# Output projection of the mixing block repacked from nine contraction tiles to eight, with the last diff-attention head spread over spare partitions

A Trainium2 kernel in Tile, reviewed for correctness before it was run.

## The reference

~~~python
import math
import jax, jax.numpy as jnp
from jax import lax
import numpy as np
D_MODEL = 1024
BATCH = 1
SEQ = 128
DEPTH = 2
DEC_BATCH = 1
DEC_SEQ = 256
PAST_LEN = 128
GRID_W = 64
Q_BLOCK = 128
D_FF = 2816
N_MOD = 9
EPS = 1e-6
ROPE_BASE = 10000.0
A_HEADS = 6
A_KV_HEADS = 2
A_HEAD_DIM = 64
B_HEADS = 4
B_KEY_DIM = 32
B_VAL_DIM = 64
B_GATE_RANK = 16
B_GATE_TAU = 16.0
B_CHUNK = 64
C_HEADS = 4
C_QK_DIM = 48
C_VAL_DIM = 2 * C_QK_DIM
A_WIDTH = A_HEADS * A_HEAD_DIM
B_WIDTH = B_HEADS * B_VAL_DIM
C_WIDTH = C_HEADS * C_VAL_DIM
MIX_WIDTH = A_WIDTH + B_WIDTH + C_WIDTH
PROJ_SPLITS = (A_WIDTH, A_KV_HEADS * A_HEAD_DIM, A_KV_HEADS * A_HEAD_DIM,
               B_HEADS * B_KEY_DIM, B_HEADS * B_KEY_DIM, B_WIDTH, 2 * B_GATE_RANK, B_WIDTH,
               2 * C_HEADS * C_QK_DIM, 2 * C_HEADS * C_QK_DIM, C_WIDTH)
PROJ_WIDTH = sum(PROJ_SPLITS)
kernel_name = 'hybrid_dit_prefix_ctx_step'
def rms_norm(x, g):
    xf = x.astype(jnp.float32)
    y = xf * lax.rsqrt(jnp.mean(xf * xf, axis=-1, keepdims=True) + EPS)
    return (y * g.astype(jnp.float32)).astype(x.dtype)
def modulate(x, shift, scale):
    return x * (1 + scale[:, None, :]) + shift[:, None, :]
def swiglu(h, wg, wu, wd):
    return (jax.nn.silu(h @ wg) * (h @ wu)) @ wd
def rope_1d(x, pos):
    m = x.shape[-1] // 2
    freqs = ROPE_BASE ** (-jnp.arange(m, dtype=jnp.float32) / m)
    ang = pos[:, None] * freqs[None, :]
    cs = jnp.cos(ang)[:, None, :].astype(x.dtype)
    sn = jnp.sin(ang)[:, None, :].astype(x.dtype)
    a, b = x[..., :m], x[..., m:]
    return jnp.concatenate([a * cs - b * sn, a * sn + b * cs], axis=-1)
def rope_2d(x, row, col):
    h = x.shape[-1] // 2
    return jnp.concatenate([rope_1d(x[..., :h], row), rope_1d(x[..., h:], col)], axis=-1)
def map_query_blocks(fn, q):
    B, T = q.shape[:2]
    nb = T // Q_BLOCK
    qb = jnp.moveaxis(q.reshape((B, nb, Q_BLOCK) + q.shape[2:]), 1, 0)
    out = jnp.moveaxis(lax.map(fn, qb), 0, 1)
    return out.reshape((B, T) + out.shape[3:])
def gqa_attention(q, k, v):
    scale = A_HEAD_DIM ** -0.5
    def block(qb):
        s = jnp.einsum('bqhgd,bkhd->bhgqk', qb, k).astype(jnp.float32) * scale
        p = jax.nn.softmax(s, axis=-1).astype(v.dtype)
        return jnp.einsum('bhgqk,bkhd->bqhgd', p, v)
    return map_query_blocks(block, q)
def diff_attention(q, k, v, lam):
    scale = C_QK_DIM ** -0.5
    def block(qb):
        s = jnp.einsum('bqhmd,bkhmd->bhmqk', qb, k).astype(jnp.float32) * scale
        p = jax.nn.softmax(s, axis=-1)
        w = (p[:, :, 0] - lam * p[:, :, 1]).astype(v.dtype)
        return jnp.einsum('bhqk,bkhd->bqhd', w, v)
    return map_query_blocks(block, q)
def gla_scan(q, k, v, log_a, s0):
    B, T, H, dk = q.shape
    dv = v.shape[-1]
    n = T // B_CHUNK
    def chunks(x):
        x = x.astype(jnp.float32).reshape(B, n, B_CHUNK, H, x.shape[-1])
        return jnp.transpose(x, (1, 0, 3, 2, 4))
    qc = chunks(q) * (dk ** -0.5)
    kc, vc, lc = chunks(k), chunks(v), chunks(log_a)
    b = jnp.cumsum(lc, axis=3)
    b_last = b[:, :, :, -1:, :]
    mask = jnp.tril(jnp.ones((B_CHUNK, B_CHUNK), dtype=bool))[:, :, None]
    diff = b[..., :, None, :] - b[..., None, :, :]
    decay = jnp.where(mask, jnp.exp(jnp.where(mask, diff, 0.0)), 0.0)
    scores = jnp.einsum('nbhid,nbhjd,nbhijd->nbhij', qc, kc, decay)
    o_intra = jnp.einsum('nbhij,nbhjv->nbhiv', scores, vc)
    q_dec = qc * jnp.exp(b)
    k_dec = kc * jnp.exp(b_last - b)
    a_last = jnp.exp(b_last[:, :, :, 0, :])
    def step(S, xs):
        qd, kd, vv, al = xs
        o = jnp.einsum('bhid,bhdv->bhiv', qd, S)
        S = al[..., None] * S + jnp.einsum('bhjd,bhjv->bhdv', kd, vv)
        return S, o
    s_fin, o_inter = lax.scan(step, s0.astype(jnp.float32), (q_dec, k_dec, vc, a_last))
    o = jnp.transpose(o_intra + o_inter, (1, 0, 3, 2, 4)).reshape(B, T, H, dv)
    return o.astype(v.dtype), s_fin.astype(v.dtype)
def gla_bidir(q, k, v, log_a_f, log_a_b, s0_f, s0_b):
    o_f, s_f = gla_scan(q, k, v, log_a_f, s0_f)
    flip = lambda x: jnp.flip(x, axis=1)
    o_b, s_b = gla_scan(flip(q), flip(k), flip(v), flip(log_a_b), s0_b)
    return o_f + flip(o_b), s_f, s_b
def token_mix(h, lp, lam_init, ctx, pos):
    B, T, _ = h.shape
    offs = [int(o) for o in np.cumsum(PROJ_SPLITS)[:-1]]
    a_q, a_k, a_v, b_q, b_k, b_v, b_g, b_r, c_q, c_k, c_v = jnp.split(h @ lp['w_in'], offs, axis=-1)
    a_q = rms_norm(a_q.reshape(B, T, A_HEADS, A_HEAD_DIM), lp['g_a_q'])
    a_k = rms_norm(a_k.reshape(B, T, A_KV_HEADS, A_HEAD_DIM), lp['g_a_k'])
    a_v = a_v.reshape(B, T, A_KV_HEADS, A_HEAD_DIM)
    c_q = rms_norm(c_q.reshape(B, T, C_HEADS, 2, C_QK_DIM), lp['g_c_q'])
    c_k = rms_norm(c_k.reshape(B, T, C_HEADS, 2, C_QK_DIM), lp['g_c_k'])
    c_v = c_v.reshape(B, T, C_HEADS, C_VAL_DIM)
    b_q = b_q.reshape(B, T, B_HEADS, B_KEY_DIM)
    b_k = b_k.reshape(B, T, B_HEADS, B_KEY_DIM)
    b_v = b_v.reshape(B, T, B_HEADS, B_VAL_DIM)
    z = jnp.einsum('btsr,srk->btsk', b_g.reshape(B, T, 2, B_GATE_RANK), lp['w_gla_up']) + lp['b_gla']
    log_a = (jax.nn.log_sigmoid(z.astype(jnp.float32)) / B_GATE_TAU).reshape(B, T, 2, B_HEADS, B_KEY_DIM)
    if ctx is None:
        keys_a, vals_a, keys_c, vals_c = a_k, a_v, c_k, c_v
        s0 = jnp.zeros((B, 2, B_HEADS, B_KEY_DIM, B_VAL_DIM), jnp.float32)
    else:
        row, col = pos
        ctx_a_k, ctx_a_v, ctx_c_k, ctx_c_v, s0 = ctx
        L = ctx_a_k.shape[1]
        a_q = rope_2d(a_q, row, col)
        keys_a = jnp.concatenate([rope_2d(a_k, row, col), ctx_a_k], axis=1)
        vals_a = jnp.concatenate([a_v, ctx_a_v], axis=1)
        c_q = rope_2d(c_q.reshape(B, T, 2 * C_HEADS, C_QK_DIM), row, col).reshape(B, T, C_HEADS, 2, C_QK_DIM)
        c_k_lat = rope_2d(c_k.reshape(B, T, 2 * C_HEADS, C_QK_DIM), row, col).reshape(B, T, C_HEADS, 2, C_QK_DIM)
        keys_c = jnp.concatenate([c_k_lat, ctx_c_k.reshape(B, L, C_HEADS, 2, C_QK_DIM)], axis=1)
        vals_c = jnp.concatenate([c_v, ctx_c_v], axis=1)
    out_a = gqa_attention(a_q.reshape(B, T, A_KV_HEADS, A_HEADS // A_KV_HEADS, A_HEAD_DIM),
                          keys_a, vals_a).reshape(B, T, A_WIDTH)
    o_b, s_f, s_b = gla_bidir(b_q, b_k, b_v, log_a[:, :, 0], log_a[:, :, 1], s0[:, 0], s0[:, 1])
    out_b = (rms_norm(o_b, lp['g_gla']) * jax.nn.silu(b_r).reshape(B, T, B_HEADS, B_VAL_DIM)).reshape(B, T, B_WIDTH)
    lq1, lk1, lq2, lk2 = lp['lam_c'].astype(jnp.float32)
    lam = jnp.exp(jnp.sum(lq1 * lk1)) - jnp.exp(jnp.sum(lq2 * lk2)) + lam_init
    out_c = diff_attention(c_q, keys_c, vals_c, lam)
    out_c = (rms_norm(out_c, lp['g_c_out']) * (1.0 - lam_init)).reshape(B, T, C_WIDTH)
    out = jnp.concatenate([out_a, out_b, out_c], axis=-1) @ lp['w_out']
    if ctx is None:
        new_ctx = (a_k, a_v, c_k.reshape(B, T, C_HEADS, 2 * C_QK_DIM), c_v, jnp.stack([s_f, s_b], axis=1))
        return out, new_ctx
    return out, None
def adaln(cond, lp):
    return (jax.nn.silu(cond) @ lp['w_ada'] + lp['b_ada']).reshape(cond.shape[0], N_MOD, D_MODEL)
def trunk_layer(x, mod, lp, lam_init, ctx=None, pos=None):
    sh1, sc1, g1, sh2, sc2, g2, sh3, sc3, g3 = (mod[:, i] for i in range(N_MOD))
    h = modulate(rms_norm(x, lp['g_norm'][0]), sh1, sc1)
    x = x + 0.5 * g1[:, None, :] * swiglu(h, lp['w_ffn_gate'][0], lp['w_ffn_up'][0], lp['w_ffn_down'][0])
    h = modulate(rms_norm(x, lp['g_norm'][1]), sh2, sc2)
    mix, new_ctx = token_mix(h, lp, lam_init, ctx, pos)
    x = x + g2[:, None, :] * mix
    h = modulate(rms_norm(x, lp['g_norm'][2]), sh3, sc3)
    x = x + 0.5 * g3[:, None, :] * swiglu(h, lp['w_ffn_gate'][1], lp['w_ffn_up'][1], lp['w_ffn_down'][1])
    return x, new_ctx
def setup_inputs(seed: int = 0) -> dict:
    key = jax.random.key(seed)
    ks = jax.random.split(key, 32)
    nrm = lambda k, shape, s: jax.random.normal(k, shape, jnp.float32) * s
    gain = lambda k, shape: 1.0 + 0.02 * jax.random.normal(k, shape, jnp.float32)
    return {
        'x_prompt': nrm(ks[0], (BATCH, SEQ, D_MODEL), 1.0),
        'x_sample': nrm(ks[1], (DEC_BATCH, DEC_SEQ, D_MODEL), 1.0),
        'c': nrm(ks[2], (DEC_BATCH, D_MODEL), 1.0),
        'cache_a_k': nrm(ks[3], (DEC_BATCH, DEPTH, PAST_LEN, A_KV_HEADS, A_HEAD_DIM), 1.0),
        'cache_a_v': nrm(ks[4], (DEC_BATCH, DEPTH, PAST_LEN, A_KV_HEADS, A_HEAD_DIM), 1.0),
        'cache_c_k': nrm(ks[5], (DEC_BATCH, DEPTH, PAST_LEN, C_HEADS, 2 * C_QK_DIM), 1.0),
        'cache_c_v': nrm(ks[6], (DEC_BATCH, DEPTH, PAST_LEN, C_HEADS, C_VAL_DIM), 1.0),
        'state_gla': nrm(ks[7], (DEC_BATCH, DEPTH, 2, B_HEADS, B_KEY_DIM, B_VAL_DIM), 2.0),
        'c_ctx': nrm(ks[8], (D_MODEL,), 1.0),
        'w_ada': nrm(ks[9], (DEPTH, D_MODEL, N_MOD * D_MODEL), 0.5 * D_MODEL ** -0.5),
        'b_ada': nrm(ks[10], (DEPTH, N_MOD * D_MODEL), 0.02),
        'g_norm': gain(ks[11], (DEPTH, 3, D_MODEL)),
        'w_ffn_gate': nrm(ks[12], (DEPTH, 2, D_MODEL, D_FF), D_MODEL ** -0.5),
        'w_ffn_up': nrm(ks[13], (DEPTH, 2, D_MODEL, D_FF), D_MODEL ** -0.5),
        'w_ffn_down': nrm(ks[14], (DEPTH, 2, D_FF, D_MODEL), D_FF ** -0.5),
        'w_in': nrm(ks[15], (DEPTH, D_MODEL, PROJ_WIDTH), D_MODEL ** -0.5),
        'g_a_q': gain(ks[16], (DEPTH, A_HEAD_DIM)),
        'g_a_k': gain(ks[17], (DEPTH, A_HEAD_DIM)),
        'w_gla_up': nrm(ks[18], (DEPTH, 2, B_GATE_RANK, B_HEADS * B_KEY_DIM), B_GATE_RANK ** -0.5),
        'b_gla': nrm(ks[19], (DEPTH, 2, B_HEADS * B_KEY_DIM), 0.1),
        'g_gla': gain(ks[20], (DEPTH, B_VAL_DIM)),
        'g_c_q': gain(ks[21], (DEPTH, 2, C_QK_DIM)),
        'g_c_k': gain(ks[22], (DEPTH, 2, C_QK_DIM)),
        'lam_c': nrm(ks[23], (DEPTH, 4, C_QK_DIM), 0.1),
        'g_c_out': gain(ks[24], (DEPTH, C_VAL_DIM)),
        'w_out': nrm(ks[25], (DEPTH, MIX_WIDTH, D_MODEL), MIX_WIDTH ** -0.5),
    }
def reference(x_prompt, x_sample, c, cache_a_k, cache_a_v, cache_c_k, cache_c_v, state_gla, c_ctx,
              w_ada, b_ada, g_norm, w_ffn_gate, w_ffn_up, w_ffn_down, w_in, g_a_q, g_a_k,
              w_gla_up, b_gla, g_gla, g_c_q, g_c_k, lam_c, g_c_out, w_out):
    layers = [dict(w_ada=w_ada[l], b_ada=b_ada[l], g_norm=g_norm[l], w_ffn_gate=w_ffn_gate[l],
                   w_ffn_up=w_ffn_up[l], w_ffn_down=w_ffn_down[l], w_in=w_in[l], g_a_q=g_a_q[l],
                   g_a_k=g_a_k[l], w_gla_up=w_gla_up[l], b_gla=b_gla[l], g_gla=g_gla[l],
                   g_c_q=g_c_q[l], g_c_k=g_c_k[l], lam_c=lam_c[l], g_c_out=g_c_out[l], w_out=w_out[l])
              for l in range(DEPTH)]
    lam_inits = [0.8 - 0.6 * math.exp(-0.3 * l) for l in range(DEPTH)]
    y = x_prompt
    ak, av, ck, cv, sg = [], [], [], [], []
    for l in range(DEPTH):
        mod = adaln(c_ctx[None, :], layers[l])
        y, (k_a, v_a, k_c, v_c, s_g) = trunk_layer(y, mod, layers[l], lam_inits[l])
        ak.append(k_a); av.append(v_a); ck.append(k_c); cv.append(v_c); sg.append(s_g)
    y_prompt = y
    T = x_sample.shape[1]
    ROWS = T // GRID_W
    row = jnp.repeat(jnp.arange(ROWS), GRID_W).astype(jnp.float32)
    col = jnp.tile(jnp.arange(GRID_W), ROWS).astype(jnp.float32)
    z = x_sample
    for l in range(DEPTH):
        mod = adaln(c, layers[l])
        ctx = (cache_a_k[:, l], cache_a_v[:, l], cache_c_k[:, l], cache_c_v[:, l], state_gla[:, l])
        z, _ = trunk_layer(z, mod, layers[l], lam_inits[l], ctx, (row, col))
    y_sample = z
    return (y_prompt, y_sample, jnp.stack(ak, axis=1), jnp.stack(av, axis=1), jnp.stack(ck, axis=1),
            jnp.stack(cv, axis=1), jnp.stack(sg, axis=1))
_drawn_inputs = setup_inputs
def setup_inputs(seed=0):
    import zlib
    import numpy as np
    out = dict(_drawn_inputs(seed))
    spreads = {}
    factors = {'cache_a_k': 5.376,
     'cache_a_v': 4.408,
     'state_gla': 3.958,
     'g_a_q': 8.0,
     'g_a_k': 2.896,
     'g_gla': 8.0,
     'g_c_q': 8.0,
     'g_c_k': 3.115,
     'lam_c': 8.0,
     'g_c_out': 8.0}
    for name, (base, spread) in spreads.items():
        noise = np.random.default_rng([zlib.crc32(name.encode()), seed]).standard_normal(out[name].shape)
        drawn = base * np.exp(spread * noise) if base else spread * noise
        out[name] = __import__('jax').numpy.asarray(drawn.astype(out[name].dtype))
    for name, factor in factors.items():
        out[name] = (out[name] * factor).astype(out[name].dtype)
    return out
~~~

## The kernel before

This version passed the check below.

Parts that the change does not touch are left out, as marked.

~~~python
import math
from contextlib import ExitStack
import numpy as np
import concourse.bass as bass
import concourse.tile as tile
from concourse import mybir
F32 = mybir.dt.float32
F32R = mybir.dt.float32r
I32 = mybir.dt.int32
U8 = mybir.dt.uint8
AF = mybir.ActivationFunctionType
ALU = mybir.AluOpType
AX = mybir.AxisListType
PSUM = bass.MemoryType.PSUM
P = 128
D = 1024
KT = 8
SEQ = 128
LAT = 256
T = SEQ + LAT
DEPTH = 2
FF = 2816
MF = FF // P
GRID_W = 64
EPS = 1e-6
LAM_INIT = [0.8 - 0.6 * math.exp(-0.3 * l) for l in range(DEPTH)]
A_PERM = (0, 3, 1, 4, 2, 5)
LEVELS = (64, 32, 16, 8, 4, 2, 1)
TAU = 16.0
DK = 32 ** -0.5
WCOL = 1024
K_ID, K_ONE, K_2I, K_BON, K_MSK = 0, 128, 256, 320, 448
K_CA = K_MSK
K_SA = K_CA + 128
K_CC = K_SA + 128
K_SC = K_CC + 96
K_END = K_SC + 96
S_C, S_BADA, S_GN, S_BG, S_GG, S_GCO = 0, 16, 160, 208, 212, 214
S_GV = 216
S_END = S_GV + 2 * 320
TW = T + 2
NRAW = 5
NADA = 4
NS = 2
N512 = 7
DCH = ((0, 8), (8, 16), (16, 22))
NHP = 18
NPR = 4
NPT = 3
ADA = (((2, 3, 4, 5, 6, 7), 19, 17, 0, 22), ((8, 9, 10, 11, 12), 16, 20, 3, 21), ((13, 14, 15, 16), 8, 20, 3, 21), ((17,), 0, 20, 3, 21))
PMM = (1, 1, 1, 0, 1, 0, 0, 0, 0, 1, 0, 0, 0, 0, 0, 0)
BC = ((0, 1), (1, 1), (2, 1), (0, 2))
SPL = 4
NRM = (0, 1)
HV = (1, 1, 1, 1, 1, 1, 1, 1)
ORDER = (
    ("ha br bq hb bk wq bv lg rq de wk st L0 rk L1 cx wa wv L2 c0 L3 c1 L4 c2 ra L5 L6 n0 s0 c3 n1 p0 ax "
     "s1 go o0 p1 p2 o1 o2").split(),
    ("br ha hb bq bk bv lg L0 wq rq wk de L1 st rk L2 wa cx wv L3 c0 ra L4 c1 c2 L5 c3 n0 L6 p0 ax "
     "go o0 p1 s0 p2 o1 n1 s1 o2").split(),
)
KORD = (
    ("c0 c1 c2 c3 b0 b1 a0 a1 a2").split(),
    ("a0 b0 b1 c0 c1 a1 c2 c3 a2").split(),
)
def build(tc, ins, outs):
    nc = tc.nc
    ctx = ExitStack()
    with ctx:
        _build(ctx, tc, nc, ins, outs)
def _build(ctx, tc, nc, I, O):
    V, S, G, PE = nc.vector, nc.scalar, nc.gpsimd, nc.tensor
    const = ctx.enter_context(tc.tile_pool(name="const", bufs=1))
    xp = ctx.enter_context(tc.tile_pool(name="xp", bufs=1))
    hp = ctx.enter_context(tc.tile_pool(name="hp", bufs=NHP))
    wp = ctx.enter_context(tc.tile_pool(name="wp", bufs=1))
    np_ = ctx.enter_context(tc.tile_pool(name="nrm", bufs=1))
    ps_mm = ctx.enter_context(tc.tile_pool(name="psm", bufs=3, space=PSUM))
    ps_ax = ctx.enter_context(tc.tile_pool(name="psx", bufs=3, space=PSUM))
    ps_ad = ctx.enter_context(tc.tile_pool(name="psa", bufs=1, space=PSUM))
    turn = {"mm": 0, "ax": 0, "own": {"mm": ("both",), "ax": ()}}
    def bank(pool, tag):
        own = turn["own"][tag]
        i = turn[tag] % (3 + len(own))
        turn[tag] += 1
        if i < 3:
            return pool.tile([P, 512], F32, tag=tag, name=tag)
        return ps_ad.tile([P, 512], F32, tag=own[i - 3], name=own[i - 3])
    def mmps():
        return bank(ps_mm, "mm")
    def axps():
        return bank(ps_ax, "ax")
    sp = const.tile([P, S_END], F32, name="sp")
    cc = const.tile([P, 16], F32, name="cc")
    nc.sync.dma_start(out=cc, in_=I["sp"][:, S_C:S_C + 16])
    csil = const.tile([P, KT, 32], F32, name="csil")
    V.memset(csil, 0.0)
    S.activation(out=csil[:, :, 0:2], in_=cc.rearrange("p (k c) -> p k c", c=2), func=AF.Silu)
    cst = const.tile([P, K_END], F32, name="cst")
    msk = const.tile([P, 6, 64], U8, name="msk")
    nlam = const.tile([P, DEPTH], F32, name="nlam")
    x = [xp.tile([P, T], F32, name=f"x{k}") for k in range(KT)]
# ... lines 103 to 106 left out
    def load_consts(i):
        for t, n, c in ((sp, "sp", S_GV), (cst, "cst", K_BON)):
            cols = slice(c, None) if i else slice(0, c)
            nc.sync.dma_start(out=t[:, cols], in_=I[n][:, cols])
    def load_consts2(w):
        mf = w[:, :6 * 64]
# ... lines 113 to 120 left out
        lm = np_.tile([P, 4], F32, tag="lm", name="lm")
# ... lines 122 to 128 left out
    mod = [const.tile([P, KT, 2], F32, name=f"mod{g}") for g in range(18)]
# ... lines 130 to 132 left out
    def ada_q(q, ks, pool):
        if ks[0] == 0:
            ada_state[q] = ps_ad.tile([P, 512], F32, tag="ada", name="ada")[:, :256]
        ps = ada_state[q]
        for i in ks:
            w = pool.tile([P, WCOL], F32, tag="araw", bufs=NADA, name="araw")
# ... lines 139 to 155 left out
    def cond_rows(pool):
        cb = pool.tile([P, 2, WCOL], F32, tag="cb", name="cb")
# ... lines 158 to 160 left out
    def cond_rows_pe(pool):
        cb = pool.tile([P, 2, WCOL], F32, tag="cb", name="cb")
        on = np_.tile([P, P], F32R, tag="rstd", name="on")
# ... lines 164 to 169 left out
        for c in range(2):
            cr.append(wp.tile([P, WCOL], F32, tag="wraw", bufs=NRAW, name="wraw").bitcast(F32R))
# ... lines 172 to 181 left out
    class AdaStream:
# ... lines 183 to 192 left out
        def step(self, left, v):
# ... lines 194 to 196 left out
            self.loaded = []
            while len(self.todo) > left:
                self.load(*self.todo.pop(0))
        def load(self, m, f):
            if self.cb is None:
                self.cb = cond_rows(self.pool)
            w = self.pool.tile([P, WCOL], F32, tag="araw", bufs=NADA, name="araw")
            nc.sync.dma_start(out=w, in_=I["w_adat"][m // 9, m % 9, f])
            self.loaded.append((m, f, w))
        def add(self, m, f, w):
            if f == 0:
                self.acc = self.pool.tile([P, KT, 2], F32, tag="aacc", bufs=2, name="aacc")
            for c in range(2):
                junk = self.pool.tile([P, WCOL], F32, tag="junk", name="junk")
# ... lines 211 to 214 left out
    def ada_end(ms, ps, sb):
        np_ = 64 * len(ms)
        V.tensor_copy(sb[:np_], ps[:np_])
        tp = axps()
# ... lines 219 to 224 left out
    def ada_vec(m, ps, k0, k1):
        l, mm = divmod(m, 9)
        n = mm // 3
        ks, w = slice(k0, k1), k1 - k0
        b = S_BADA + m * KT
        V.tensor_tensor(out=mod[m][:, ks, :], in0=ps,
                        in1=sp[:, b + k0:b + k1][:, :, None].to_broadcast([P, w, 2]), op=ALU.add)
        if mm % 3 == 1:
            if k0 == 0:
                aeff[l, n] = const.tile([P, KT, 2], F32, name=f"ae{l}{n}")
            g = S_GN + (l * 3 + n) * KT
            V.scalar_tensor_tensor(out=aeff[l, n][:, ks, :], in0=mod[m][:, ks, :], scalar=1.0,
                                   in1=sp[:, g + k0:g + k1][:, :, None].to_broadcast([P, w, 2]),
                                   op0=ALU.add, op1=ALU.mult)
        elif mm % 3 == 2:
            if n == 1:
                gate[l, n] = mod[m]
            else:
                if k0 == 0:
                    gate[l, n] = const.tile([P, KT, 2], F32, name=f"gt{l}{n}")
                V.tensor_scalar(out=gate[l, n][:, ks, :], in0=mod[m][:, ks, :], scalar1=0.5, scalar2=None, op0=ALU.mult)
    def shift(l, n):
        return mod[l * 9 + 3 * n]
    def load_split(src, cols=WCOL):
        raw = wp.tile([P, WCOL], F32, tag="wraw", bufs=NRAW, name="wraw")
        di = nc.sync.dma_start(out=raw[:, :cols] if len(src.shape) == 2 else
                               raw[:, :cols].rearrange("p (j c) -> p j c", j=src.shape[1]), in_=src)
        hi = wp.tile([P, WCOL], F32R, tag="whi", bufs=3, name="whi")
        lo = wp.tile([P, WCOL], F32R, tag="wlo", bufs=3, name="wlo")
        S.activation(out=hi[:, :cols], in_=raw[:, :cols], func=AF.Copy)
        vi = V.tensor_tensor(out=lo[:, :cols], in0=raw[:, :cols], in1=hi[:, :cols].bitcast(F32), op=ALU.subtract)
        return hi, lo, vi, di
    def mm3(ps, lh, ll, rh, rl, start, stop):
        PE.matmul(ps, lhsT=lh, rhs=rh, start=start, stop=False)
        PE.matmul(ps, lhsT=lh, rhs=rl, start=False, stop=False)
        return PE.matmul(ps, lhsT=ll, rhs=rh, start=False, stop=stop)
    def warm(ps, n, c=384):
        for _ in range(n):
            PE.matmul(ps[:, c:c + P], lhsT=ones, rhs=ident, start=True, stop=True)
    def newton(pool, ss, n, scale, parts, tag):
        m = pool.tile([P, n], F32, tag=tag + "m", name="nm")[:parts]
        V.tensor_scalar(out=m, in0=ss, scalar1=scale, scalar2=EPS, op0=ALU.mult, op1=ALU.add)
        s = pool.tile([P, n], I32, tag=tag + "s", name="ns")[:parts]
        V.tensor_scalar(out=s, in0=m.bitcast(I32), scalar1=1, scalar2=None, op0=ALU.logical_shift_right)
        y = pool.tile([P, n], F32, tag=tag + "y", bufs=2, name="ny")[:parts]
        V.tensor_scalar(out=y.bitcast(I32), in0=s, scalar1=-1.0, scalar2=float(0x5f3759df), op0=ALU.mult, op1=ALU.add)
        mh = pool.tile([P, n], F32, tag=tag + "h", name="nh")[:parts]
        V.tensor_scalar(out=mh, in0=m, scalar1=-0.5, scalar2=None, op0=ALU.mult)
        for _ in range(3):
            a = pool.tile([P, n], F32, tag=tag + "a", name="na")[:parts]
            V.tensor_tensor(out=a, in0=y, in1=y, op=ALU.mult)
            V.tensor_tensor(out=a, in0=a, in1=mh, op=ALU.mult)
            y2 = pool.tile([P, n], F32, tag=tag + "y", bufs=2, name="ny")[:parts]
            V.scalar_tensor_tensor(out=y2, in0=a, scalar=1.5, in1=y, op0=ALU.add, op1=ALU.mult)
            y = y2
        return y
    def rsq_bcast(pool, srcs, cols, scale, parts, tag, t, r):
        n = len(srcs)
        nb = cols // 32
        for i, s in enumerate(srcs):
            V.transpose(out=t[:, i, :], in_=s)
        y = newton(pool, t.rearrange("p n (a b) -> p (n a) b", b=32)[:, :, 0], n * nb, scale, parts, tag)
        V.transpose(out=r.rearrange("p n (a b) -> p (n a) b", b=32),
                    in_=y[:, :, None].to_broadcast([parts, n * nb, 32]))
        return r
    def ht():
        return np_.tile([P, TW], F32, tag="ht", bufs=4, name="ht")
# ... lines 292 to 298 left out
    def new_acc():
        return np_.tile([P, T], F32, tag="acc", name="acc")
    GRP = ((0, SEQ, 0), (SEQ, T, 1))
    def h_pair(w):
        return [hp.tile([P, TW], F32R, tag="h", name="h")[:, :w] for _ in range(2)]
    def make_u(l, n, k):
        hi, lo = h_pair(TW)
        ae, sh = aeff[l, n][:, k, :], shift(l, n)[:, k, :]
        for a, b, c in GRP:
# ... lines 308 to 314 left out
    def make_rstd(acc, ps=None):
# ... lines 316 to 321 left out
        r = np_.tile([P, T], F32, tag="rstd", name="rstd")
# ... lines 323 to 353 left out
    def bias_cols(ps, scale=1.0, parts=P):
        b = np_.tile([P, 2], F32, tag="bc", bufs=4, name="bc")[:parts]
# ... lines 356 to 371 left out
    def ffn(l, i, us, acc, nxt):
        n = 2 * i
        with tc.tile_pool(name=f"ffn{l}{i}", bufs=1) as fp:
# ... lines 375 to 377 left out
            def weights(m, hf=None):
# ... lines 379 to 381 left out
                return [(w[0][:, 256 * j:256 * j + 256], w[1][:, 256 * j:256 * j + 256], w[2], w[3]) for j in range(2)]
            def gate_up(m, pgu, ws, k0=0, k1=KT, mix=False, mid=None):
                ks = range(k0, k1)
                for k, j in ([(k, j) for k in ks for j in range(2)] if mix else [(k, j) for j in range(2) for k in ks]):
# ... lines 386 to 391 left out
            def swiglu(m, pgu, pi):
                pg, pu = pgu
                s = fp.tile([P, 512], F32, tag="s", bufs=2, name="s")[:, :T]
# ... lines 395 to 398 left out
                u = fp.tile([P, T], F32, tag="u", bufs=2, name="u")
# ... lines 400 to 404 left out
                hi = fp.tile([P, T], F32R, tag="a", bufs=2 * MF, name="ahi")
                S.activation(out=hi, in_=s, func=AF.Copy)
                lo = fp.tile([P, T], F32R, tag="a", bufs=2 * MF, name="alo")
# ... lines 408 to 410 left out
                if (l, i) == (0, 0) and m == 3:
                    sv["w"] = w2 = fp.tile([P, WCOL], F32, tag="araw", bufs=NADA, name="araw")
# ... lines 413 to 484 left out
    def mixing(l, us, acc, nxt):
        turn["own"] = {"mm": ("both",), "ax": ("ada",)}
        r_ = make_rstd(acc)
        with tc.tile_pool(name=f"mix{l}", bufs=1) as mp:
            def mt(shape, tag, bufs=1, dt=F32):
                return mp.tile(shape, dt, tag=tag, bufs=bufs, name=tag)
# ... lines 491 to 514 left out
            sbr = mt([P, 2, T], "sbr")
            def proj_t(i, dst, func, parts=P, scale=1.0):
                w = load_split(I["wit"][l, i])
                ps = mmps()
# ... lines 519 to 565 left out
            def norm_h(a, b):
                for k in range(a, b):
                    hs.append(make_h(l, 1, k, r_))
            def qk_norm(pss, parts, n, d):
                w = n * d
                ss = mt([P, 3, 8], "ss", 2)
# ... lines 572 to 583 left out
                return xs, [y[:, 8 * t:8 * t + 8][:, :, None].to_broadcast([P, n, d]) for t in range(3)]
            def rope(dst, src, n, d, t, ck, sk):
                m = d // 4
                cs = cst[:, ck + t * d:ck + (t + 1) * d]
# ... lines 588 to 607 left out
            def smax_x(ps, n, f=None):
# ... lines 609 to 616 left out
                V.reciprocal(rs, sm)
                if f is not None:
                    V.tensor_scalar(out=rs, in0=rs, scalar1=f, scalar2=None, op0=ALU.mult)
                V.tensor_tensor(out=p, in0=p, in1=rs[:, :, None].to_broadcast([P, n, P]), op=ALU.mult)
                return p
            def to_pt(p, n, dst):
                ps = (mmps if PMM[12] else axps)()
                for i in range(n):
                    pi = PE.transpose(ps[:, i * P:(i + 1) * P], p[:, i, :], ident)
                S.activation(out=dst, in_=ps[:, :n * P].rearrange("p (a b) -> p a b", a=n), func=AF.Copy)
                return pi
            ptx = mt([P, 2, 3, P], "ptx")
            def a_ctx(g):
                r = slice(64 * g, 64 * g + 64)
                ps = (mmps if PMM[11] else axps)()[:, :T].rearrange("p (a b) -> p a b", a=3)
                for i in range(3):
                    PE.matmul(ps[:, i, :], lhsT=qta[r, i, 0:P], rhs=ktx[r, :], start=True, stop=True)
                to_pt(smax_x(ps, 3), 3, ptx[:, g])
            moa = []
            def a_probs(i):
                pts = [mt([P, 3, LAT], "pt", NPT), mt([P, 3, LAT], *(("e", 3) if i else ("pt", NPT)))]
                for t in range(2):
                    pp = [mmps() for _ in range(2)]
                    for g in range(2):
                        r = slice(64 * g, 64 * g + 64)
                        PE.matmul(pp[g][:, :T], lhsT=qta[r, i, (t + 1) * P:(t + 2) * P], rhs=kta[r, :], start=True,
                                  stop=True)
                    for p in pp:
                        warm(p, 1)
                    for g, (p, rs) in enumerate(smax(p[:, :T]) for p in pp):
                        S.activation(out=p, in_=p, func=AF.Copy, scale=rs)
                        to_pt(p.rearrange("p (a b) -> p a b", a=3), 3, pts[g][:, :, t * P:(t + 1) * P])
                return pts
            def a_out(i, pts):
                po = (mmps if PMM[6 + i] else axps)()[:, :T]
                for k in range(4):
                    for g in range(2):
                        r = slice(64 * g, 64 * g + 64)
                        if k == 0:
                            PE.matmul(po[r, 0:P], lhsT=av[:, 0, r], rhs=ptx[:, g, i, :], start=True, stop=True)
                        else:
                            PE.matmul(po[r, P:T], lhsT=av[:, k, r], rhs=pts[g][:, k - 1, :],
                                      start=(k == 1), stop=(k == 3))
                hi = hp.tile([P, TW], F32R, tag="h", name="ohi")[:, :T]
                S.activation(out=hi, in_=po, func=AF.Copy)
                lo = hp.tile([P, TW], F32R, tag="h", name="olo")[:, :T]
                V.tensor_tensor(out=lo, in0=po, in1=hi.bitcast(F32), op=ALU.subtract)
                moa.append((P, hi, lo))
            ptc_ = []
            def c_ctx():
                pr = []
                for m in range(2):
                    r = slice(64 * m, 64 * m + 64)
                    ps = (mmps if PMM[3] else axps)().rearrange("p (a b) -> p a b", a=4)
                    for h in range(4):
                        PE.matmul(ps[:, h, :], lhsT=qtc[r, h, 0:P], rhs=ktc[r, h, T:T + P], start=True, stop=True)
                    pr.append(smax_x(ps, 4, nl if m else None))
                V.tensor_tensor(out=pr[0], in0=pr[0], in1=pr[1], op=ALU.add)
                ptc_.append(mt([P, 2, 3, P], "ptx").rearrange("p a b c -> p (a b) c")[:, 0:4, :])
                to_pt(pr[0], 4, ptc_[0])
            moc = []
            def c_head(h, oc, osq, pss):
                pt = mt([P, 3, LAT], "pt", NPT)
                for t in range(2):
                    pp = [(mmps if PMM[4] else axps)() for _ in range(2)]
                    if h == t == 0:
                        warm(pp[0], 8)
                    for m in range(2):
                        r = slice(64 * m, 64 * m + 64)
                        PE.matmul(pp[m][:, :T], lhsT=qtc[r, h, (t + 1) * P:(t + 2) * P], rhs=ktc[r, h, 0:T],
                                  start=True, stop=True)
                    for p in pp:
                        warm(p, 1)
                    pp = [p[:, :T] for p in pp]
                    (p0, r0), (p1, r1) = map(smax, pp)
                    V.tensor_tensor(out=r1, in0=r1, in1=nl, op=ALU.mult)
                    if NRM[1]:
                        S.activation(out=p1, in_=p1, func=AF.Copy, scale=r1)
                    else:
                        V.tensor_scalar(out=p1, in0=p1, scalar1=r1, scalar2=None, op0=ALU.mult)
                    V.scalar_tensor_tensor(out=p0, in0=p0, scalar=r0, in1=p1, op0=ALU.mult, op1=ALU.add)
                    pi = to_pt(p0.rearrange("p (a b) -> p a b", a=3), 3, pt[:, :, t * P:(t + 1) * P])
                po = (mmps if PMM[5] else axps)()[:96, :T]
                vs = slice(96 * h, 96 * h + 96)
                PE.matmul(po[:, 0:P], lhsT=cv[:, 0, vs], rhs=ptc_[0][:, h, :], start=True, stop=True)
                for k in range(3):
                    PE.matmul(po[:, P:T], lhsT=cv[:, k + 1, vs], rhs=pt[:, k, :], start=(k == 0), stop=(k == 2))
                S.activation(out=osq, in_=po, func=AF.Square)
                S.activation(out=oc, in_=po, func=AF.Copy)
                ps = (mmps if PMM[14] else axps)()[:96, :T]
                PE.matmul(ps, lhsT=ones[:96, :96], rhs=osq, start=True, stop=True)
                pss.append(ps)
            cp = {}
            def c_first(j):
                cp[j] = mt([P, 2, T], "oc", 2)[:96], mt([P, 2, T], "pt", NPT)[:96], []
                c_next(j, 0)
            def c_next(j, i):
                oc, osq, pss = cp[j]
                c_head(2 * j + i, oc[:, i, :], osq[:, i, :], pss)
            def c_norm(j):
                oc, osq, pss = cp[j]
                r = rsq_bcast(mp, pss, T, 1.0 / 96, 96, "c", osq, osq)
                V.scalar_tensor_tensor(out=oc, in0=oc, scalar=gco[:96], in1=r, op0=ALU.mult, op1=ALU.mult)
            def c_split(j):
                oc = cp[j][0]
                for i in range(2):
                    hi = hp.tile([P, TW], F32R, tag="h", name="chi")[:96, :T]
                    S.activation(out=hi, in_=oc[:, i, :], func=AF.Copy)
                    lo = hp.tile([P, TW], F32R, tag="h", name="clo")[:96, :T]
                    V.tensor_tensor(out=lo, in0=oc[:, i, :], in1=hi.bitcast(F32), op=ALU.subtract)
                    moc.append((96, hi, lo))
            bv = mt([P, 3, 256], "bv")
            de = mt([P, 8, P], "de")
            dec = mt([P, 2], "dec")
            st = mt([P, 2, 64], "st")
            def bv_proj():
                for t, ps in enumerate(proj_m("wbv", 288, 2)):
                    S.activation(out=bv[:, t, :], in_=ps[:, 0:256], func=AF.Copy)
                    if t == 0:
                        bt = t512(96).rearrange("p (t c) -> p t c", t=3)
                    S.activation(out=bt[:, t, :], in_=ps[:, 256:288], func=AF.Copy)
                ps = axps()[:32, :T]
                for t in range(3):
                    PE.transpose(ps[:, t * P:(t + 1) * P], bt[:, t, :], ident)
                S.activation(out=bg, in_=ps, func=AF.Copy)
            def decayed():
                dx = mt([P, 2, T], "e", 3).rearrange("p a t -> p (a t)")[:, :512].rearrange("p (a b) -> p a b", a=4)
                S.activation(out=de[:, 0:2, :], in_=c0[:, 1:3, 1:129], func=AF.Exp, scale=it)
                V.tensor_tensor(out=dx[:, 0:2, :], in0=c1[:, 1:3, 128:129].to_broadcast([P, 2, P]),
                                in1=c1[:, 1:3, 0:128], op=ALU.subtract)
                V.tensor_tensor(out=dx[:, 2:4, :], in0=c0[:, 0:2, 128:129].to_broadcast([P, 2, P]),
                                in1=c0[:, 0:2, 1:129], op=ALU.subtract)
                S.activation(out=de[:, 2:6, :], in_=dx, func=AF.Exp, scale=it)
                S.activation(out=de[:, 6, :], in_=c1[:, 0, 0:128], func=AF.Exp, scale=it)
                S.activation(out=de[:, 7, :], in_=c1[:, 2, 0:128], func=AF.Exp, scale=it)
                S.activation(out=dec[:, 0:1], in_=c0[:, 1, 128:129], func=AF.Exp, scale=it)
                S.activation(out=dec[:, 1:2], in_=c1[:, 2, 128:129], func=AF.Exp, scale=it)
                ql = qk[:, 0, SEQ:].rearrange("p (c t) -> p c t", c=2)
                kl = qk[:, 1, :].rearrange("p (c t) -> p c t", c=3)
                V.tensor_tensor(out=de[:, 0:2, :], in0=de[:, 0:2, :], in1=ql, op=ALU.mult)
                V.tensor_tensor(out=de[:, 2:4, :], in0=de[:, 2:4, :], in1=ql, op=ALU.mult)
                V.tensor_tensor(out=de[:, 4:6, :], in0=de[:, 4:6, :], in1=kl[:, 0:2, :], op=ALU.mult)
                V.tensor_tensor(out=de[:, 6, :], in0=de[:, 6, :], in1=kl[:, 0, :], op=ALU.mult)
                V.tensor_tensor(out=de[:, 7, :], in0=de[:, 7, :], in1=kl[:, 2, :], op=ALU.mult)
            def states():
                ps = axps()
                for i in range(4):
                    PE.transpose(ps[:, i * P:(i + 1) * P], de[:, 4 + i, :], ident)
                kdt = mt([P, 2, T], "e", 3).rearrange("p a t -> p (a t)")[:, :512].rearrange("p (a b) -> p a b", a=4)
                S.activation(out=kdt.rearrange("p a b -> p (a b)"), in_=ps, func=AF.Copy)
                ps = axps()
                for i, t in enumerate((0, 1, 0, 2)):
                    for h in range(4):
                        PE.matmul(ps[32 * h:32 * h + 32, i * 64:i * 64 + 64], lhsT=kdt[:, i, 32 * h:32 * h + 32],
                                  rhs=bv[:, t, 64 * h:64 * h + 64], start=True, stop=True)
                ns = t512(128).rearrange("p (a b) -> p a b", a=2)
                V.tensor_copy(ns, ps[:, 0:256].rearrange("p (d s v) -> p d s v", d=2, s=2)[:, :, 0, :])
                nc.sync.dma_start(out=O["nst"][l], in_=ns)
                for d in range(2):
                    V.scalar_tensor_tensor(out=st[:, d, :], in0=s0[:, d, :], scalar=dec[:, d:d + 1],
                                           in1=ps[:, (2 * d + 1) * 64:(2 * d + 2) * 64], op0=ALU.mult, op1=ALU.add)
            sd = [mt([P, 2, 3, 64], f"sd{i}") for i in range(2)]
# ... lines 779 to 796 left out
            def gla_level(li):
# ... lines 798 to 811 left out
                for h in range(4):
                    ps = scores(e[:, 0, :], e[:, 1, :], h, li == 0)
                    i, j = divmod(h, 2)
                    if li == 0:
                        for f in range(2):
                            r = slice(64 * f, 64 * f + 64)
                            S.activation(out=sc[i][r, j, :, 64 * (1 - f):64 * (2 - f)], in_=ps[r], func=AF.Copy)
                    else:
                        V.copy_predicated(out=sd[i][:, j], mask=msk[:, li - 1, None, :].to_broadcast([P, 3, 64]), data=ps)
                    if li == 6 and j == 1:
                        for f in range(2):
                            r = slice(64 * f, 64 * f + 64)
                            G.tensor_copy(sc[i][r, :, :, 64 * f:64 * f + 64], sd[i][r])
            mob = []
            def gla_out():
                ot = mt([P, 2, T], "e", 3)
                for i in range(2):
                    po = [(mmps if PMM[9] else axps)()[64 * j:64 * j + 64, :T] for j in range(2)]
                    for c in range(3):
                        for step in range(3 if c else 1):
                            for j in range(2):
                                h = 2 * i + j
                                r = slice(32 * h, 32 * h + 32)
                                pc = po[j][:, c * P:(c + 1) * P]
                                if step == 0:
                                    PE.matmul(pc, lhsT=bv[:, c, 64 * h:64 * h + 64], rhs=sc[i][:, j, c, :],
                                              start=True, stop=(c == 0))
                                elif step == 1:
                                    PE.matmul(pc, lhsT=s0[r, 0, :] if c == 1 else st[r, 0, :], rhs=de[r, c - 1, :],
                                              start=False, stop=False)
                                else:
                                    PE.matmul(pc, lhsT=st[r, 1, :] if c == 1 else s0[r, 1, :], rhs=de[r, c + 1, :],
                                              start=False, stop=True)
                    for j in range(2):
                        S.activation(out=ot[64 * j:64 * j + 64, i, :], in_=po[j], func=AF.Copy)
                oq = mt([P, 2, T], "e", 3)
                S.activation(out=oq, in_=ot, func=AF.Square)
                pss = []
                for i in range(2):
                    ps = (mmps if PMM[15] else axps)()[:, :T]
                    PE.matmul(ps, lhsT=bones, rhs=oq[:, i, :], start=True, stop=True)
                    pss.append(ps)
                r = rsq_bcast(mp, pss, T, 1.0 / 64, P, "b", oq, mt([P, 2, T], "e", 3))
                V.tensor_tensor(out=ot, in0=ot, in1=r, op=ALU.mult)
                V.scalar_tensor_tensor(out=ot, in0=ot, scalar=sp[:, S_GG + l:S_GG + l + 1], in1=sbr,
                                       op0=ALU.mult, op1=ALU.mult)
                for i in range(2):
                    hi = hp.tile([P, TW], F32R, tag="h", name="bhi")[:, :T]
                    lo = hp.tile([P, TW], F32R, tag="h", name="blo")[:, :T]
                    S.activation(out=hi, in_=ot[:, i, :], func=AF.Copy)
                    V.tensor_tensor(out=lo, in0=ot[:, i, :], in1=hi.bitcast(F32), op=ALU.subtract)
                    mob.append((P, hi, lo))
            def a_proj():
                pa = proj_m("wa", 512, 2)
                sv["a"] = qk_norm(pa, ((0, 6, 64, gq[:, 0:64]), (384, 2, 64, gq[:, 64:128])), 8, 64)
            def a_rope():
                xa, ra = sv["a"]
                for t in range(3):
                    V.tensor_tensor(out=xa[t], in0=xa[t], in1=ra[t], op=ALU.mult)
                    if t:
                        xr = t512()
                        rope(xr.rearrange("p (h d) -> p h d", h=8), xa[t], 8, 64, t - 1, K_CA, K_SA)
                    else:
                        xr = xa[0].rearrange("p h d -> p (h d)")
                        nc.sync.dma_start(out=O["nak"][l], in_=xr[:, 384:512])
                    ps = (mmps if PMM[13] else axps)()
                    warm(ps, 2)
                    for i in range(4):
                        PE.transpose(ps[:, i * P:(i + 1) * P], xr[:, i * P:(i + 1) * P], ident)
                    S.activation(out=qta[:, :, t * P:(t + 1) * P],
                                 in_=ps[:, :384].rearrange("p (a b) -> p a b", a=3), func=AF.Copy)
                    kd = ktx if t == 0 else kta[:, (t - 1) * P:t * P]
                    S.activation(out=kd, in_=ps[:, 384:512], func=AF.Copy)
            def v_proj():
                pv = proj_m("wv", 512, 2)
                for t in range(3):
                    S.activation(out=av[:, t, :], in_=pv[t][:, 0:128], func=AF.Copy)
                    S.activation(out=cv[:, t, :], in_=pv[t][:, 128:512], func=AF.Copy)
                nc.sync.dma_start(out=O["nav"][l], in_=av[:, 0, :])
                nc.sync.dma_start(out=O["ncv"][l], in_=cv[:, 0, :])
            def c_proj(w):
                pc = proj_m(("wcq", "wck")[w], 384, 2)
                sv[w] = qk_norm(pc, ((0, 4, 96, gq[:, 128 + 96 * w:224 + 96 * w]),), 8, 48)
            def c_rope(w):
                xc, rc = sv[w]
                for t in range(3):
                    pad = t512().rearrange("p (a b) -> p a b", a=8)
                    G.memset(pad[:, :, 48:64], 0.0)
                    if t == 0:
                        V.tensor_tensor(out=pad[:, :, 0:48], in0=xc[t], in1=rc[t], op=ALU.mult)
                        if w == 1:
                            nc.sync.dma_start(out=O["nck"][l].rearrange("p (h d) -> p h d", h=8), in_=pad[:, :, 0:48])
                    else:
                        V.tensor_tensor(out=xc[t], in0=xc[t], in1=rc[t], op=ALU.mult)
# ... lines 906 to 912 left out
                    if w == 0:
                        dst = qtc[:, :, t * P:(t + 1) * P]
                    else:
                        dst = ktc[:, :, T:T + P] if t == 0 else ktc[:, :, (t - 1) * P:t * P]
                    S.activation(out=dst, in_=pv4, func=AF.Copy)
            def probs(i):
                sv["p", i] = a_probs(i)
            def a_ctxs():
                a_ctx(0)
                a_ctx(1)
            stages = {"br": b_r, "lg": decays,
                      "bq": lambda: proj_t(0, qk[:, 0, :], AF.Identity, P, DK),
                      "bk": lambda: proj_t(1, qk[:, 1, :], AF.Identity),
                      "ha": lambda: norm_h(0, 4), "hb": lambda: norm_h(4, 8), "bv": bv_proj, "de": decayed, "st": states,
                      "L0": lambda: (gla_diag(), gla_level(0)), "wa": a_proj, "ra": a_rope, "wv": v_proj,
                      "ax": a_ctxs, "cx": c_ctx, "c0": lambda: c_first(0), "c1": lambda: c_next(0, 1), "n0": lambda: c_norm(0),
                      "c2": lambda: c_first(1), "c3": lambda: c_next(1, 1), "n1": lambda: c_norm(1), "s0": lambda: c_split(0), "s1": lambda: c_split(1),
                      "go": gla_out, "wq": lambda: c_proj(0), "rq": lambda: c_rope(0), "wk": lambda: c_proj(1),
                      "rk": lambda: c_rope(1)}
            for i in range(1, 7):
                stages[f"L{i}"] = lambda i=i: gla_level(i)
            for i in range(3):
                stages[f"p{i}"] = lambda i=i: probs(i)
                stages[f"o{i}"] = lambda i=i: a_out(i, sv["p", i])
            for name in ORDER[l]:
                stages[name]()
            turn["own"] = {"mm": ("both",), "ax": ()}
            mo = [{"a": moa, "b": mob, "c": moc}[n[0]][int(n[1])] for n in KORD[l]]
            acc = new_acc()
            us = []
            for m in range(KT):
                ps = mmps()
                if m == 0:
                    warm(ps, 4)
                ps = ps[:, :T]
                for k0, k1 in ((0, 5), (5, 9)):
                    w = load_split(I["wo"][l, m][:, k0 * P:k1 * P], (k1 - k0) * P)
                    for k in range(k0, k1):
                        c = (k - k0) * P
                        n, hi, lo = mo[k]
                        mm3(ps, w[0][:n, c:c + P], w[1][:n, c:c + P], hi, lo, k == 0, k == 8)
                end_tile(l, 1, m, ps, acc, nxt, None)
            us = [make_u(*nxt, k) for k in range(KT)]
        return us, acc
    us, acc = ffn(0, 0, None, None, (0, 1))
    us, acc = mixing(0, us, acc, (0, 2))
    us, acc = ffn(0, 1, us, acc, (1, 0))
    us, acc = ffn(1, 0, us, acc, (1, 1))
    us, acc = mixing(1, us, acc, (1, 2))
    ffn(1, 1, us, acc, None)
_OUTS = {
    "y": (KT, P, T), "nak": (DEPTH, P, 128), "nav": (DEPTH, P, 128), "nck": (DEPTH, P, 384),
    "ncv": (DEPTH, P, 384), "nst": (DEPTH, P, 2, 64),
}
def _consts():
    f = np.float32
# ... lines 969 to 974 left out
    c[:, K_2I:K_2I + 64] = 2 * np.tile(np.eye(64, dtype=f), (2, 1))
# ... lines 976 to 980 left out
    for ck, sk, d in ((K_CA, K_SA, 64), (K_CC, K_SC, 48)):
        m = d // 4
        fr = np.power(f(10000.0), -np.arange(m, dtype=f) / f(m)).astype(f)
        ang = (pos[:, :, None] * fr).astype(f)
        cs, sn = np.cos(ang), np.sin(ang)
        cs = np.stack([cs, cs], 2).reshape(2, 128, d)
        sn = np.stack([-sn, sn], 2).reshape(2, 128, d)
        c[:, ck:ck + 2 * d] = cs.transpose(1, 0, 2).reshape(128, 2 * d)
        c[:, sk:sk + 2 * d] = sn.transpose(1, 0, 2).reshape(128, 2 * d)
    return c, msk.reshape(P, 6 * 64)
def _layout(a):
# ... lines 992 to 1008 left out
    r["lam"] = np.tile(a["lam_c"].reshape(1, -1), (P, 1))
# ... lines 1010 to 1058 left out
def kernel(**inputs):
# ... lines 1060 to 1064 left out
    I = {k[3:]: nc.dram_tensor(k, v.shape, mybir.dt.from_np(v.dtype), kind="ExternalInput").ap()
         for k, v in arrays.items()}
    O = {k: nc.dram_tensor("out_" + k, s, F32, kind="ExternalOutput").ap() for k, s in _OUTS.items()}
# ... lines 1068 to 1078 left out
~~~

## The change

Each diff-attention head fills only 96 of 128 partitions, so the output projection used nine contraction tiles for 1024 rows. The change cuts head c3 into three 32-row pieces and places them in partitions 96 to 127 of heads c0, c1 and c2, which leaves eight full tiles. `c_norm(1)` writes the pieces, `wo_parts` loads the matching weight rows with a few DMAs, and `load_split` accepts such a list of parts. The residual subtraction in `load_split` becomes a `scalar_tensor_tensor` with the same value.

~~~diff
--- before.py
+++ after.py
@@ -53,16 +53,16 @@
 SPL = 4
 NRM = (0, 1)
 HV = (1, 1, 1, 1, 1, 1, 1, 1)
 ORDER = (
-    ("ha br bq hb bk wq bv lg rq de wk st L0 rk L1 cx wa wv L2 c0 L3 c1 L4 c2 ra L5 L6 n0 s0 c3 n1 p0 ax "
-     "s1 go o0 p1 p2 o1 o2").split(),
+    ("ha br bq hb bk wq bv lg rq de wk st L0 rk L1 cx wa wv L2 c0 L3 c1 L4 c2 ra L5 L6 n0 c3 n1 p0 ax "
+     "s0 s1 go o0 p1 p2 o1 o2").split(),
     ("br ha hb bq bk bv lg L0 wq rq wk de L1 st rk L2 wa cx wv L3 c0 ra L4 c1 c2 L5 c3 n0 L6 p0 ax "
      "go o0 p1 s0 p2 o1 n1 s1 o2").split(),
 )
 KORD = (
-    ("c0 c1 c2 c3 b0 b1 a0 a1 a2").split(),
-    ("a0 b0 b1 c0 c1 a1 c2 c3 a2").split(),
+    ("c0 c1 c2 b0 b1 a0 a1 a2 c3").split(),
+    ("a0 b0 b1 a1 c0 c1 c2 a2 c3").split(),
 )
 def build(tc, ins, outs):
     nc = tc.nc
     ctx = ExitStack()
@@ -246,14 +246,18 @@
     def shift(l, n):
         return mod[l * 9 + 3 * n]
     def load_split(src, cols=WCOL):
         raw = wp.tile([P, WCOL], F32, tag="wraw", bufs=NRAW, name="wraw")
-        di = nc.sync.dma_start(out=raw[:, :cols] if len(src.shape) == 2 else
-                               raw[:, :cols].rearrange("p (j c) -> p j c", j=src.shape[1]), in_=src)
+        for rows, cs, part in (src if isinstance(src, list) else [(slice(0, P), slice(0, cols), src)]):
+            dst = raw[rows, cs]
+            if len(part.shape) == 3:
+                dst = dst.rearrange("p (j c) -> p j c", j=part.shape[1])
+            di = nc.sync.dma_start(out=dst, in_=part)
         hi = wp.tile([P, WCOL], F32R, tag="whi", bufs=3, name="whi")
         lo = wp.tile([P, WCOL], F32R, tag="wlo", bufs=3, name="wlo")
         S.activation(out=hi[:, :cols], in_=raw[:, :cols], func=AF.Copy)
-        vi = V.tensor_tensor(out=lo[:, :cols], in0=raw[:, :cols], in1=hi[:, :cols].bitcast(F32), op=ALU.subtract)
+        vi = V.scalar_tensor_tensor(out=lo[:, :cols], in0=raw[:, :cols], scalar=1.0, in1=hi[:, :cols].bitcast(F32),
+                                    op0=ALU.mult, op1=ALU.subtract)
         return hi, lo, vi, di
     def mm3(ps, lh, ll, rh, rl, start, stop):
         PE.matmul(ps, lhsT=lh, rhs=rh, start=start, stop=False)
         PE.matmul(ps, lhsT=lh, rhs=rl, start=False, stop=False)
@@ -660,9 +664,9 @@
                 hi = hp.tile([P, TW], F32R, tag="h", name="ohi")[:, :T]
                 S.activation(out=hi, in_=po, func=AF.Copy)
                 lo = hp.tile([P, TW], F32R, tag="h", name="olo")[:, :T]
                 V.tensor_tensor(out=lo, in0=po, in1=hi.bitcast(F32), op=ALU.subtract)
-                moa.append((P, hi, lo))
+                moa.append((hi, lo))
             ptc_ = []
             def c_ctx():
                 pr = []
                 for m in range(2):
@@ -707,25 +711,32 @@
                 PE.matmul(ps, lhsT=ones[:96, :96], rhs=osq, start=True, stop=True)
                 pss.append(ps)
             cp = {}
             def c_first(j):
-                cp[j] = mt([P, 2, T], "oc", 2)[:96], mt([P, 2, T], "pt", NPT)[:96], []
+                cp[j] = mt([P, 2, T], "oc", 2), mt([P, 2, T], "pt", NPT)[:96], []
                 c_next(j, 0)
             def c_next(j, i):
                 oc, osq, pss = cp[j]
-                c_head(2 * j + i, oc[:, i, :], osq[:, i, :], pss)
+                c_head(2 * j + i, oc[:96, i, :], osq[:, i, :], pss)
             def c_norm(j):
                 oc, osq, pss = cp[j]
                 r = rsq_bcast(mp, pss, T, 1.0 / 96, 96, "c", osq, osq)
-                V.scalar_tensor_tensor(out=oc, in0=oc, scalar=gco[:96], in1=r, op0=ALU.mult, op1=ALU.mult)
+                n = 2 - j
+                V.scalar_tensor_tensor(out=oc[:96, :n], in0=oc[:96, :n], scalar=gco[:96], in1=r[:, :n],
+                                       op0=ALU.mult, op1=ALU.mult)
+                if j:
+                    for i in range(3):
+                        q = slice(32 * i, 32 * i + 32)
+                        V.scalar_tensor_tensor(out=cp[i // 2][0][96:P, i % 2, :], in0=oc[q, 1, :], scalar=gco[q],
+                                               in1=r[q, 1, :], op0=ALU.mult, op1=ALU.mult)
             def c_split(j):
-                oc = cp[j][0]
-                for i in range(2):
-                    hi = hp.tile([P, TW], F32R, tag="h", name="chi")[:96, :T]
-                    S.activation(out=hi, in_=oc[:, i, :], func=AF.Copy)
-                    lo = hp.tile([P, TW], F32R, tag="h", name="clo")[:96, :T]
-                    V.tensor_tensor(out=lo, in0=oc[:, i, :], in1=hi.bitcast(F32), op=ALU.subtract)
-                    moc.append((96, hi, lo))
+                for i in range(2 - j):
+                    oc = cp[j][0][:, i, :]
+                    hi = hp.tile([P, TW], F32R, tag="h", name="chi")[:, :T]
+                    S.activation(out=hi, in_=oc, func=AF.Copy)
+                    lo = hp.tile([P, TW], F32R, tag="h", name="clo")[:, :T]
+                    V.tensor_tensor(out=lo, in0=oc, in1=hi.bitcast(F32), op=ALU.subtract)
+                    moc.append((hi, lo))
             bv = mt([P, 3, 256], "bv")
             de = mt([P, 8, P], "de")
             dec = mt([P, 2], "dec")
             st = mt([P, 2, 64], "st")
@@ -859,9 +870,9 @@
                     hi = hp.tile([P, TW], F32R, tag="h", name="bhi")[:, :T]
                     lo = hp.tile([P, TW], F32R, tag="h", name="blo")[:, :T]
                     S.activation(out=hi, in_=ot[:, i, :], func=AF.Copy)
                     V.tensor_tensor(out=lo, in0=ot[:, i, :], in1=hi.bitcast(F32), op=ALU.subtract)
-                    mob.append((P, hi, lo))
+                    mob.append((hi, lo))
             def a_proj():
                 pa = proj_m("wa", 512, 2)
                 sv["a"] = qk_norm(pa, ((0, 6, 64, gq[:, 0:64]), (384, 2, 64, gq[:, 64:128])), 8, 64)
             def a_rope():
@@ -936,22 +947,34 @@
                 stages[f"o{i}"] = lambda i=i: a_out(i, sv["p", i])
             for name in ORDER[l]:
                 stages[name]()
             turn["own"] = {"mm": ("both",), "ax": ()}
-            mo = [{"a": moa, "b": mob, "c": moc}[n[0]][int(n[1])] for n in KORD[l]]
+            mo = [{"a": moa, "b": mob, "c": moc}[n[0]][int(n[1])] for n in KORD[l][:KT]]
+            kc = KORD[l].index("c0")
+            def wo_parts(w, k0, k1):
+                if not k0 <= kc < k1:
+                    return w[:, k0 * P:k1 * P]
+                b = (kc - k0) * P
+                parts = [(slice(0, 96), slice(0, (k1 - k0) * P), w[0:96, k0 * P:k1 * P]),
+                         (slice(96, P), slice(b, b + 3 * P),
+                          w[0:96, KT * P:(KT + 1) * P].rearrange("(j p) c -> p j c", j=3))]
+                for k in range(k0, k1):
+                    if not kc <= k < kc + 3:
+                        parts.append((slice(96, P), slice((k - k0) * P, (k - k0 + 1) * P), w[96:P, k * P:(k + 1) * P]))
+                return parts
             acc = new_acc()
             us = []
             for m in range(KT):
                 ps = mmps()
                 if m == 0:
                     warm(ps, 4)
                 ps = ps[:, :T]
-                for k0, k1 in ((0, 5), (5, 9)):
-                    w = load_split(I["wo"][l, m][:, k0 * P:k1 * P], (k1 - k0) * P)
+                for k0, k1 in ((0, 4), (4, 8)):
+                    w = load_split(wo_parts(I["wo"][l, m], k0, k1), (k1 - k0) * P)
                     for k in range(k0, k1):
                         c = (k - k0) * P
-                        n, hi, lo = mo[k]
-                        mm3(ps, w[0][:n, c:c + P], w[1][:n, c:c + P], hi, lo, k == 0, k == 8)
+                        hi, lo = mo[k]
+                        mm3(ps, w[0][:, c:c + P], w[1][:, c:c + P], hi, lo, k == 0, k == KT - 1)
                 end_tile(l, 1, m, ps, acc, nxt, None)
             us = [make_u(*nxt, k) for k in range(KT)]
         return us, acc
     us, acc = ffn(0, 0, None, None, (0, 1))
~~~

## The check

The check is the build for the chip, then a run in the instruction-level simulator with its race detector on. The run must end, and the outputs must be finite and agree with the reference within bounds. The ways it can end:

A. it passes
B. a data race: two accesses to the same memory (SBUF, PSUM or DRAM) that nothing orders, a PSUM bank conflict among them
C. a semaphore race: a wait that different increments can meet, or an increment or clear that is not ordered with a wait and can change what the wait sees
D. deadlock or hang: instructions wait on each other for ever, whether the build finds the cycle, the simulator stops, or the run times out
E. NaN or inf turns up in an output or on the way
F. wrong values: finite, but they differ from the reference by more than the check allows
G. a read of memory that was never written or still holds another tile's data, or an access out of bounds
H. the build refuses the kernel: no space, an operand or instruction that the hardware rules do not allow, or a check of the builder such as low-precision accumulation
I. the chip stops the program with an error

## The review, before the run

**Activation packing.** `c_first` now keeps the full tile: `cp[j] = mt([P, 2, T], "oc", 2), ...`. `c_head` still writes only `oc[:96, i, :]`. Partitions 96 to 127 have exactly one writer, the loop under `if j:` in `c_norm`. It runs only in stage `n1` and fills `cp[0]` index 0, `cp[0]` index 1 and `cp[1]` index 0.

The reader is `c_split`, which now takes all 128 partitions: `oc = cp[j][0][:, i, :]`, then `S.activation(out=hi, in_=oc, func=AF.Copy)`. Stage `s0` reads both halves of `cp[0]`, so `n1` must precede `s0` in both layers.

- Layer 0: the order is now `n0 c3 n1 p0 ax s0 s1`. `n1` comes first, so all 128 partitions are written. Safe.
- Layer 1: `ORDER[1]` was not edited. It still ends `go o0 p1 s0 p2 o1 n1 s1 o2`. `s0` is traced before `n1`, so `cp[0][0][96:128, 0:2, :]` has no writer when it is read.

Tile cannot repair this. It takes dependencies in the order the code emits them. The write in `n1` becomes a write-after-read that waits for `s0`, not a producer for it.

In layer 1 the `oc` tile sits in pool `mix1`, opened after the layer-0 mixing pool and three FFN pools have closed. The 32 partitions therefore most likely hold an older tile's bytes, and the simulator refuses such a read. If they were never written, they hold NaN. Were the read let through, `hi` and `lo` for c0 and c1 would carry garbage in rows 96 to 127. Those rows would be multiplied by the c3 weights for rows 0 to 63. This is the place that deserves the least trust.

**Partition shift.** `out=cp[i // 2][0][96:P, i % 2, :]` with inputs at `q = 32*i`: `in0`, `scalar` and `in1` share a start quadrant. Only the output differs, and it spans 32 partitions. The Trainium skill, in its VectorE page, ties the two-input hazard and the compiler's refusal to inputs in different quadrants, which does not apply here. Input and output never overlap; for i = 2 they are at index 1 and index 0.

**Weight packing.** `w[0:96, KT*P:(KT+1)*P].rearrange("(j p) c -> p j c", j=3)` puts c3 row 32j+p at partition 96+p of block kc+j. That matches the activation slices. c3 is last in both `KORD` rows. kc is 0 for layer 0 and 4 for layer 1, so c0 to c2 fall inside one half, (0,4) or (4,8). The three DMAs cover all 128 partitions of all four blocks: rows 0:96, the c3 pieces, and rows 96:128 of the single non-c block. No weight gap.

**Indices.** `moc` receives two entries from `s0` and one from `s1`, and `KORD[l][:KT]` asks only for c0, c1 and c2. `hp` demand for the mixed outputs falls from 18 to 16 tiles against `NHP = 18`. `stop` moves to `k == KT - 1`. All consistent.

**`load_split`.** Non-list callers get the same destination as before. The DMAs write disjoint regions of `raw`, and Tile orders the copy and subtraction after them. `raw * 1.0 - hi` equals the old subtraction.

**Slots.** Moving `s0` later in layer 0 holds the `oc` slot of `cp[0]` longer, but only two such tiles exist. `c_norm` still uses `osq` in place. No wait cycle found.

**Races.** In layer 1 the 96-row writes and the `s0` read are ordered by Tile, and the late `n1` write waits for the read. The fault is missing data rather than missing order.

A 2%, B 1%, C 1%, D 2%, E 5%, F 3%, G 83%, H 3%, I 0%.

Forecast: G

## The result

The version read memory that it had not written, or went out of bounds.

~~~text
RuntimeError: Attempt to read data for sbuf tensor oc_12769 (id: 2335) accessed memory that's potentially conflicting with
  - araw_11156 (line 203, 
~~~

## The repair

A later version passed the same check. Against the failing version:

~~~diff
--- before.py
+++ after.py
@@ -51,19 +51,19 @@
 PMM = (1, 1, 1, 0, 1, 0, 0, 0, 0, 1, 0, 0, 0, 0, 0, 0)
 BC = ((0, 1), (1, 1), (2, 1), (0, 2))
 SPL = 4
 NRM = (0, 1)
 HV = (1, 1, 1, 1, 1, 1, 1, 1)
 ORDER = (
     ("ha br bq hb bk wq bv lg rq de wk st L0 rk L1 cx wa wv L2 c0 L3 c1 L4 c2 ra L5 L6 n0 c3 n1 p0 ax "
      "s0 s1 go o0 p1 p2 o1 o2").split(),
     ("br ha hb bq bk bv lg L0 wq rq wk de L1 st rk L2 wa cx wv L3 c0 ra L4 c1 c2 L5 c3 n0 L6 p0 ax "
-     "go o0 p1 s0 p2 o1 n1 s1 o2").split(),
+     "go n1 o0 p1 s0 p2 s1 o1 o2").split(),
 )
 KORD = (
     ("c0 c1 c2 b0 b1 a0 a1 a2 c3").split(),
     ("a0 b0 b1 a1 c0 c1 c2 a2 c3").split(),
 )
 def build(tc, ins, outs):
     nc = tc.nc
     ctx = ExitStack()
     with ctx:
~~~

## Why

**The fault.** The change makes each `oc` half that `c_split` reads a full 128-partition operand, but fills the top 32 partitions only in stage `n1`. The layer-1 stage order was left as it was.

`c_first` now keeps the whole tile: `cp[j] = mt([P, 2, T], "oc", 2), ...`. `c_head` still writes only the first 96 partitions, because it receives `oc[:96, i, :]`. Stage `n0` also stays inside `oc[:96, :n]`.

The only writer of partitions 96 to 127 is the loop under `if j:` in `c_norm`, with `out=cp[i // 2][0][96:P, i % 2, :]`. It runs only in `c_norm(1)`, which is stage `n1`. For i = 0 and 1 it fills the two halves of `cp[0]`; for i = 2 it fills half 0 of `cp[1]`.

The reader is `c_split`. It used to stop at 96 rows. Now it takes `oc = cp[j][0][:, i, :]` and runs `S.activation(out=hi, in_=oc, func=AF.Copy)` over all 128 partitions. Stage `s0` does this for both halves of `cp[0]`.

- Layer 0 was reordered to `n0 c3 n1 p0 ax s0 s1`, so the writer comes first.
- Layer 1 still ends `go o0 p1 s0 p2 o1 n1 s1 o2`. When `s0` is emitted, partitions 96 to 127 of both halves of `cp[0]` have no earlier write. The later `n1` write can only be ordered after that read; it cannot feed it.

**The message.** The tensor read is `oc_12769`, and `mt` names tiles by tag, so it is an `oc` tile. The conflicting owner is `araw_11156`, from line 203. Counting from the omission markers, that line is the `araw` allocation in `AdaStream.load`, whose tile is filled from `w_adat`. At least some bytes of the unwritten rows still belonged to that older weight tile, and the simulator refuses such a read. `c_norm` reads `oc` only within the 96 rows that `c_head` wrote, so the shown code leaves `c_split` in layer 1 as the one unsupported read.

**The repair.** It edits only the second line of `ORDER[1]`, which becomes `go n1 o0 p1 s0 p2 s1 o1 o2`. Moving `n1` ahead of `s0` is what removes the fault. `c3` already precedes `n1`, so its inputs exist, and all three pieces are written before either split reads them. This is a cure: the rows now hold the head-c3 values that the packed weights expect. No read was narrowed and no memset was added.

Moving `s1` ahead of `o1` has no part in it. In the failing order `s1` already followed `n1`, and half 0 of `cp[1]` was complete by then. Leaving `n1` in place and moving `s0` to just after it should also remove the fault (not run).

The rest of the change (`wo_parts`, the DMA list in `load_split`, the `scalar_tensor_tensor` residual, eight contraction tiles) is untouched by the repair. It passes with the repaired version.

**Not settled.** The message is cut off. It names neither the layer, the instruction nor the partitions, and may have listed further owners. The pool that held this `araw` tile depends on lines left out. The layer-1 reading rests on the code and on the repair touching nothing else.

## On a chip

By the code it would do harm on a chip: in layer 1, `s0` would copy whatever bytes lay in partitions 96 to 127 of heads c0 and c1. The full-height `mm3` would then multiply them by the c3 weights for rows 0 to 63, giving a wrong `y` with no error that anything shown would raise. This was not run on a chip.

## The review in hindsight

The forecast was right. The deciding step was to treat the widened read as a new obligation, "`n1` must precede `s0` in both layers", and then to walk both rows of `ORDER` separately. That exposed "`ORDER[1]` was not edited. It still ends `go o0 p1 s0 p2 o1 n1 s1 o2`".

The review also closed the easy escape: Tile follows code order, so the late write becomes a write-after-read and not a producer. From the closed pools it judged that an older tile's bytes were likelier than NaN, which is what the message reports. Its clearance of the partition shift, the weight slices and `load_split` is consistent with a repair that left all three alone. There is no real flaw to name.

## What to carry to other kernels

When a change widens a read from part of a tile to the whole tile, list the writer of every newly read partition and check that it comes before the read in code order. Where the order is a table with one row per layer, check each row; here one row was updated and the other was not. A scheduler that derives dependencies from code order will make a late write wait for the read, and will not turn it into the producer.
